# A change to a kernel

A Trainium2 kernel in raw Bass. Each change is traced through the code before it is run; then its result is given, and at the end why.

## The inputs

From the reference program:

~~~python
D_MODEL = 2048
BATCH = 1
SEQ = 256
DEPTH = 2
CHUNK = 64
EPS = 1e-6
A_BLOCK = 128
A_GROUPS = 4
A_WIDTH = D_MODEL // 2
A_GROUP_DIM = A_WIDTH // A_GROUPS
B_WINDOWS = (2, 4, 8, 16)
B_GROUPS = len(B_WINDOWS)
B_WIDTH = D_MODEL // 2
B_GROUP_DIM = B_WIDTH // B_GROUPS
EVEN_IN = 2 * A_WIDTH + B_WIDTH
EVEN_MIX = A_WIDTH + B_WIDTH
C_HEADS = 16
C_HEAD_DIM = 128
C_WIDTH = C_HEADS * C_HEAD_DIM
Q_BLOCK = 128
ODD_IN = 3 * C_WIDTH + C_HEADS
D_FF = 5632
CONV_WIDTH = 3
N_EVEN = (DEPTH + 1) // 2
N_ODD = DEPTH // 2
kernel_name = 'hybrid_gmlp_pool_fox_encoder'
_drawn_inputs = setup_inputs
def setup_inputs(seed: int = 0) -> dict:
    key = jax.random.key(seed)
    ks = jax.random.split(key, 20)
    f32 = jnp.float32
    def nrm(k, shape, scale):
        return jax.random.normal(k, shape, f32) * scale
    return {
        'x': nrm(ks[0], (BATCH, SEQ, D_MODEL), 1.0),
        'norm_mix_g': 1.0 + nrm(ks[1], (DEPTH, D_MODEL), 0.05),
        'norm_ffn_g': 1.0 + nrm(ks[2], (DEPTH, D_MODEL), 0.05),
        'final_norm_g': 1.0 + nrm(ks[3], (D_MODEL,), 0.05),
        'w_in_even': nrm(ks[4], (N_EVEN, D_MODEL, EVEN_IN), D_MODEL ** -0.5),
        'ln_v_g': 1.0 + nrm(ks[5], (N_EVEN, A_GROUPS, A_GROUP_DIM), 0.05),
        'ln_v_b': nrm(ks[6], (N_EVEN, A_GROUPS, A_GROUP_DIM), 0.02),
        'w_spatial': nrm(ks[7], (N_EVEN, A_GROUPS, A_BLOCK, A_BLOCK), A_BLOCK ** -0.5),
        'b_spatial': 1.0 + nrm(ks[8], (N_EVEN, A_GROUPS, A_BLOCK), 0.1),
        'w_pool': nrm(ks[9], (N_EVEN, B_GROUPS, B_GROUP_DIM, B_GROUP_DIM), B_GROUP_DIM ** -0.5),
        'pool_scale': 1.0 + nrm(ks[10], (N_EVEN, B_WIDTH), 0.1),
        'w_out_even': nrm(ks[11], (N_EVEN, EVEN_MIX, D_MODEL), EVEN_MIX ** -0.5),
        'w_in_odd': nrm(ks[12], (N_ODD, D_MODEL, ODD_IN), D_MODEL ** -0.5),
        'b_forget': jax.random.uniform(ks[13], (N_ODD, C_HEADS), f32, 1.0, 5.0),
        'w_out_odd': nrm(ks[14], (N_ODD, C_WIDTH, D_MODEL), C_WIDTH ** -0.5),
        'w_up': nrm(ks[15], (DEPTH, D_MODEL, 2 * D_FF), D_MODEL ** -0.5),
        'conv_w': nrm(ks[16], (DEPTH, CONV_WIDTH, 2 * D_FF), CONV_WIDTH ** -0.5),
        'conv_b': nrm(ks[17], (DEPTH, 2 * D_FF), 0.02),
        'w_down': nrm(ks[18], (DEPTH, D_FF, D_MODEL), D_FF ** -0.5),
    }
def setup_inputs(seed=0):
    import zlib
    import numpy as np
    out = dict(_drawn_inputs(seed))
    spreads = {}
    factors = {'ln_v_g': 3.074, 'ln_v_b': 7.312, 'conv_b': 3.409}
    for name, (base, spread) in spreads.items():
        noise = np.random.default_rng([zlib.crc32(name.encode()), seed]).standard_normal(out[name].shape)
        drawn = base * np.exp(spread * noise) if base else spread * noise
        out[name] = __import__('jax').numpy.asarray(drawn.astype(out[name].dtype))
    for name, factor in factors.items():
        out[name] = (out[name] * factor).astype(out[name].dtype)
    return out
~~~

## The kernel

This version passes the check below. Parts that the changes do not touch are left out, as marked.

~~~python
from contextlib import ExitStack
import concourse.bass as bass
from concourse import mybir
ALU = mybir.AluOpType
ACT = mybir.ActivationFunctionType
F32 = mybir.dt.float32
F32R = mybir.dt.float32r
AX_X = mybir.AxisListType.X
P = 128
RING = 4
LEAD = 3
PIECE = 2048
KC = 16
TOK = 256
# ... lines 15 to 20 left out
def build(nc, x_in, norm_mix_g, norm_ffn_g, final_norm_g, w_in_even, ln_v_g, ln_v_b, w_spatial,
# ... lines 22 to 25 left out
    HEADS = b_forget.shape[1]
# ... lines 27 to 62 left out
    with ExitStack() as ctx:
        def sb(name, shape, dt=F32):
            return ctx.enter_context(nc.sbuf_tensor(name, shape, dt))
        def sem(name):
            return ctx.enter_context(nc.semaphore(name))
        psT = ctx.enter_context(nc.psum_tensor("ps_turned", [P, 4, 512], F32))
        psA = ctx.enter_context(nc.psum_tensor("ps_straight", [P, 4, 512], F32))
        x = sb("x", [P, 2, D])
        H = sb("h_split", [P, KC, 2 * TOK], F32R)
        Y = sb("y_split", [P, KC, 2 * TOK], F32R)
        raw = sb("w_raw", [P, RING, PIECE])
        wh = sb("w_high", [P, RING, PIECE], F32R)
        wl = sb("w_low", [P, RING, PIECE], F32R)
# ... lines 76 to 82 left out
        small = sb("small", [P, 160])
        causal = sb("causal", [P, P])
        work = sb("work", [P, 5760])
        ssq = small[:, 0:8].rearrange("p (t n) -> p t n", t=2)
        ms, sd, rr, nt = (small[:, 8 + 2 * i:10 + 2 * i] for i in range(4))
        rstd = small[:, 16:18]
        vsum, vmu, vsq, vvar, vsd, vrr, vnt = (small[:, 24 + 8 * i:32 + 8 * i] for i in range(7))
# ... lines 90 to 95 stand in the diff
        rows = work[0:88, 5184:5312]
        conv_rows = work[0:2 * FT, 2048:3072].rearrange("p (l j c) -> p l j c", l=2, j=4)
        WT = work[:, 2048:2560].rearrange("p (g t) -> p g t", g=AG)
        WTsum = work[:, 2560:3072].rearrange("p (g t) -> p g t", g=AG)
        bs = work[:, 3072:3584].rearrange("p (g t) -> p g t", g=AG)
        pp, pa, pb = (work[:, 4096 + 544 * i:4640 + 544 * i].rearrange("p (m t) -> p m t", m=2) for i in range(3))
# ... lines 102 to 121 left out
        final_g = work[:, 0:2048]
        scaled = raw[:, 0:2, :]
        s_raw = [sem(f"raw_landed{i}") for i in range(RING)]
        s_x = [sem(f"x_landed{i}") for i in range(4)]
        s_gains = sem("mixer_gains_landed")
        s_rows = sem("rows_landed")
        s_conv = sem("conv_rows_landed")
        s_sp = sem("spatial_landed")
        s_bs = sem("spatial_bias_landed")
        s_wf = sem("forget_weights_landed")
        s_fg = sem("final_gain_landed")
# ... lines 133 to 141 stand in the diff
        s_vec = sem("vectors_turned")
        s_cols = sem("columns_ready")
        s_spT = sem("spatial_turned")
        s_WT = sem("spatial_weights_ready")
        s_wsum = sem("spatial_sums_done")
# ... lines 147 to 149 left out
        s_turn_hi = sem("turned_high")
        s_turned = sem("h_ready")
# ... lines 152 to 208 left out
        s_last = sem("last_sums_done")
        s_xlast = sem("last_sums_added")
        s_sqlast = sem("last_squares_summed")
# ... lines 212 to 216 left out
        s_out = sem("out_stored")
        s_vc = sem("vector_chain")
        s_ac = sem("scalar_chain")
        def quad(w, q, c):
            return w[:, 4 * q:4 * q + 4, 512 * c:512 * c + 512]
        def half(w, k, c):
            return w[:, 8 * k:8 * k + 8, c:c + 256]
        def turned_bank(s, n, kk):
            ps, b = (psA, 0) if n == 3 and s in (1, 3) else (psT, 2 * (n % 2))
            return ps[:, b + kk // 2, TOK * (kk % 2):TOK * (kk % 2) + TOK]
        block = ctx.enter_context(nc.Block())
        @block.sync
        def _(sp):
            def load(c, src, r=0):
                if not (isinstance(r, int) and c < RING):
                    sp.wait_ge(s_low, at(c - RING + 1, 12, r))
                kk = src.shape[1]
                sp.dma_start(raw[:, c % RING, :].rearrange("p (k n) -> p k n", k=kk), src)\
                    .then_inc(s_raw[c % RING], 16)
            for c in range(2):
                for q in range(4):
                    if c == 0 and q == 0:
# ... lines 239 to 246 stand in the diff
                        sp.dma_start(x[:, :, 512 * q:512 * q + 512], X_IN[:, :, 512 * q:512 * q + 512])\
                            .then_inc(s_x[q], 16)
                    load(N_V0 + 4 * c + q, quad(W_IN0, q, 2 + c))
                if c == 0:
                    sp.dma_start(rows[32:64, :], norm_ffn_g.rearrange("l (m p) -> (l m) p", p=P)).then_inc(s_rows, 16)
                    sp.dma_start(rows[64:72, :], pool_scale[0].rearrange("(m p) -> m p", p=P)).then_inc(s_rows, 16)
                    sp.dma_start(rows[72:80, :], ln_v_g[0].rearrange("g (m p) -> (g m) p", p=P)).then_inc(s_rows, 16)
                    sp.dma_start(rows[80:88, :], ln_v_b[0].rearrange("g (m p) -> (g m) p", p=P)).then_inc(s_rows, 16)
                    for l in range(2):
                        sp.dma_start(conv_rows[:, l, 0:3, :], conv_w[l].rearrange("j (m p) -> m j p", p=P)).then_inc(s_conv, 16)
                        sp.dma_start(conv_rows[:, l, 3, :], conv_b[l].rearrange("(m p) -> m p", p=P)).then_inc(s_conv, 16)
                    sp.dma_start(w_sp, w_spatial[0].rearrange("g t s -> t g s")).then_inc(s_sp, 16)
                    sp.dma_start(bs, b_spatial[0:1, :, :].to_broadcast([P, AG, P])).then_inc(s_bs, 16)
# ... lines 260 to 267 left out
            for n, (c, q) in enumerate(OUT0_ORDER):
                load(N_OUT0 + n, quad(W_OUT0, q, c))
            def load_ffn(l):
                B = N_FFN[l]
                def panels(c, g, pair, r=0):
                    for j, first in enumerate((0, FF)):
                        for k in range(2):
                            col = value(sp, at(512 * g + 256 * pair + first, 512, r))
                            load(c + 2 * j + k, W_UP[l][:, 8 * k:8 * k + 8, bass.ds(col, 256)], r)
                def down(c, g, r=0):
                    row = value(sp, at(4 * g, 4, r))
# ... lines 279 to 284 left out
                with sp.Fori(0, NG - 2) as r:
# ... lines 286 to 293 left out
            def load_heads(r):
                first = N_MIX1 - 12
                col = value(sp, at(2 * D - 512, 512, r))
                for q in range(4):
                    load(first + q, W_IN1[:, 4 * q:4 * q + 4, bass.ds(col, 512)], r)
                for pair in range(2):
                    for j in range(2):
                        col = value(sp, at(256 * pair + D * j - 512, 512, r))
                        for k in range(2):
                            load(first + 4 + 4 * pair + 2 * j + k, W_IN1[:, 8 * k:8 * k + 8, bass.ds(col, 256)], r)
            with sp.Fori(1, 5) as r:
                load_heads(r)
            for n, (c, q) in enumerate(OUT1_ORDER):
                load(N_OUT1 + n, quad(W_OUT1, q, c))
            load_ffn(1)
            for t in range(2):
                for h in range(2):
                    sp.wait_ge(s_fin0, 2 * t + h + 1)
                    sp.dma_start(OUT[:, t, 640 * h:640 * h + 640], scaled[:, t, 640 * h:640 * h + 640]).then_inc(s_out, 16)
            sp.wait_ge(s_out, 96)
        @block.gpsimd
        def _(pool):
# ... lines 316 to 338 left out
            def bias_tile(m, r=0):
# ... lines 340 to 346 left out
                for h in range(2):
                    ins = pool.tensor_tensor(diagonal[:, h], diagonal[:, h], causal[:, :].unsqueeze(1).to_broadcast([P, 2, P]), ALU.add)
# ... lines 349 to 353 left out
        def _(a):
            def fenced(ins, s, count):
                ins.then_inc(s, 1)
                a.wait_ge(s, count)
            chain = [0]
            def link(ins):
                chain[0] += 1
                fenced(ins, s_ac, chain[0])
            def high(c, r=0):
# ... lines 363 to 365 left out
                a.wait_ge(s_raw[s], at(16 * (c // RING + 1), 16 * 12 // RING, r))
                if not (isinstance(r, int) and c < RING):
                    a.wait_ge(s_used, at(c - RING + 1, 12, r))
                a.activation(wh[:, s, :], raw[:, s, :], ACT.Copy).then_inc(s_high, 1)
            def copy_low_half(q, slot, c, r=0, bank=None):
# ... lines 371 to 374 left out
                src = psT[:, 2 * slot:2 * slot + 2, TOK:] if bank is None else psA[:, bank:bank + 2, TOK:]
                fenced(a.activation(spare, src, ACT.Copy), s_spare, at(q + 1, 4, r))
            def squares(s, n):
# ... lines 378 to 385 left out
                for t in range(2):
                    ins = a.activation(spare.rearrange("p m t -> p (m t)"), x[:, t, 512 * n:512 * n + 512], ACT.Square,
                                       accum_out=ssq[:, t, n:n + 1])
                    if t == 0:
                        link(ins)
                fenced(ins, s_sq, 4 * s + n + 1)
            def turned_high(s, n):
                if s == 0 and n == 0:
                    a.wait_ge(s_turn_a, 1)
                else:
# ... lines 396 to 405 stand in the diff
                a.wait_ge(s_ms, s + 1)
                fenced(a.activation(sd, ms, ACT.Sqrt), s_sd, s + 1)
            a.dma_start(rows[0:32, :], norm_mix_g.rearrange("l (m p) -> (l m) p", p=P)).then_inc(s_gains, 16)
            a.wait_ge(s_const, 3)
            link(a.activation(small[:, 136:152], ones[:, 0:16], ACT.Square))
# ... lines 411 to 417 stand in the diff
                if n < LEAD:
                    high(n)
            def gelu_v(c):
                a.wait_ge(s_used, N_V0 + 4 * c + 4)
                if c == 0:
                    a.wait_ge(s_diag, 1)
                for t in range(2):
                    for g in range(2):
                        i = 4 * t + 2 * c + g
                        ins = a.activation(z[:, t, 512 * c + GD * g:512 * c + GD * g + GD],
                                           psA[:, 2 * c + t, GD * g:GD * g + GD], ACT.Gelu,
                                           scale=rstd[:, t:t + 1], accum_out=vsum[:, i:i + 1])
                fenced(ins, s_z, c + 1)
            def z_squares(t):
                a.wait_ge(s_mu, 1)
                for g in range(AG):
                    i = 4 * t + g
                    ins = a.activation(pb[:, 0, 0:GD], z[:, t, GD * g:GD * g + GD], ACT.Square,
                                       bias=vmu[:, i:i + 1], accum_out=vsq[:, i:i + 1])
                    if g < AG - 1:
                        link(ins)
                fenced(ins, s_zsq, t + 1)
            def pooled_high(j):
                a.wait_ge(s_p, j + 1)
                fenced(a.activation(Y[:, 2 * j:2 * j + 2, 0:TOK], pa[:, :, 16:], ACT.Copy), s_phi, j + 1)
            def yb_high(j):
                a.wait_ge(s_added, Q_WPOOL + j + 1)
                for m in range(2):
                    i = 2 * j + m
                    ins = a.activation(Y[:, 8 + i, 0:TOK], wp_sum[j % 2][:, m, :], ACT.Copy, scale=cols[:, 64 + i:65 + i])
# ... lines 448 to 451 left out
            def ya_high(j):
# ... lines 453 to 455 left out
                fenced(a.activation(Y[:, 2 * j:2 * j + 2, 0:TOK], ub, ACT.Copy), s_yahi, j + 1)
            for n in range(N_OUT0 + 16):
# ... lines 458 to 480 left out
                if n in (N_WPOOL - 1, N_WPOOL):
                    for j in (0, 1) if n < N_WPOOL else (2, 3):
                        if j < 3:
                            a.wait_ge(s_wp, j + 1)
                        copy_low_half(Q_WPOOL + j, 0, n if j == 3 else None, bank=2 * (j % 2))
# ... lines 486 to 516 left out
            def ffn(l):
# ... lines 518 to 553 left out
                for k in range(16):
# ... lines 555 to 580 left out
                    if k == 10 and l == 1:
                        a.wait_ge(s_actlo, 4 * NG)
                        a.dma_start(final_g, final_norm_g.unsqueeze(0).to_broadcast([P, D])).then_inc(s_fg, 16)
# ... lines 584 to 588 left out
            def head_exp(hh, r=0):
                a.wait_ge(s_mx, at(hh + 1, 4, r))
                a.activation(probs[:, 0:P], probs[:, 0:P], ACT.Exp, bias=nmax[:, 0:1], accum_out=rsum[:, 0:1])
                fenced(a.activation(probs[:, P:3 * P], probs[:, P:3 * P], ACT.Exp, bias=nmax[:, 1:2],
                                    accum_out=rsum[:, 1:2]), s_exp, at(hh + 1, 4, r))
            def head_probsT(hh, bank, r=0):
# ... lines 595 to 597 left out
                fenced(a.activation(probsT, bank[:, 0:3 * P], ACT.Copy), s_ptc, at(hh + 1, 4, r))
            def head_high(hh, bank, r=0):
                a.wait_ge(s_att, at(hh + 1, 4, r))
                fenced(a.activation(Y[:, bass.ds(at(hh, 4, r), 1), 0:TOK].rearrange("p a t -> p (a t)"), bank[:, 0:TOK],
                                    ACT.Copy), s_atthi, at(hh + 1, 4, r))
            def heads_of_group(first, r=0):
                c = N_MIX1 + 12 * first
                for k in range(12):
# ... lines 606 to 611 left out
                    if first == 0 and k == 2:
                        a.wait_ge(s_f, 1)
                        fenced(a.activation(fT, psA[0:2 * HEADS, 2, :], ACT.Copy), s_fT, 1)
                    if first == 0 and k == 3:
                        a.wait_ge(s_fl, 1)
                        link(a.activation(fe, fe, ACT.Exp))
                        fenced(a.activation(fe, fe, ACT.Ln, bias=1.0), s_fe, 1)
                    if first and k in (0, 2, 4):
                        head_probsT(hh - 3 + k // 2, psA[:, 3, :], r)
                    if first and k in (1, 3, 5):
                        head_high(hh - 3 + k // 2, psA[:, 3, :], r)
                    if k == 10:
                        head_probsT(hh, psA[:, 3, :], r)
                    if k == 11:
                        head_high(hh, psA[:, 3, :], r)
                    high(c + k + LEAD, r)
                    if k == 5:
# ... lines 629 to 633 left out
                        for t in range(2):
                            ins = a.activation(v[:, t, :], psA[:, t, :], ACT.Copy, scale=rstd[:, t:t + 1])
# ... lines 636 to 646 left out
            OB, PB, O14 = psT[:, 3, :], psT[:, 3, :], psT[:, 1, :]
            for k in range(16):
                if k == 0:
                    head_probsT(13, psA[:, 3, :])
# ... lines 651 to 657 left out
                    turned_high(3, {8: 0, 9: 1, 13: 2}[k])
                high(N_OUT1 + k + LEAD)
                if k in (1, 3):
                    head_exp(14 + k // 2)
                if k in (7, 8, 12):
# ... lines 663 to 672 stand in the diff
            def finish(t):
                a.wait_ge(s_final, t + 1)
                fenced(a.activation(scaled[:, t, 1280:D], scaled[:, t, 1280:D], ACT.Copy, scale=rstd[:, t:t + 1]),
                       s_fin1, t + 1)
                a.dma_start(OUT[:, t, 1280:D], scaled[:, t, 1280:D]).then_inc(s_out, 16)
# ... lines 678 to 687 left out
        def _(ve):
            def fenced(ins, s, count):
                ins.then_inc(s, 1)
                ve.wait_ge(s, count)
            chain = {"n": 0, "r": 0, "step": 0}
            def link(ins):
                chain["n"] += 1
                fenced(ins, s_vc, at(chain["n"], chain["step"], chain["r"]))
            def low(c, r=0):
# ... lines 697 to 699 left out
                ve.wait_ge(s_high, at(c + 1, 12, r))
                if not (isinstance(r, int) and c < RING):
                    ve.wait_ge(s_used, at(c - RING + 1, 12, r))
                ve.tensor_tensor(wl[:, s, :], raw[:, s, :], wh[:, s, :].bitcast(F32), ALU.subtract).then_inc(s_low, 1)
            def add_halves(to, q, slot, r=0, bank=None):
                ve.wait_ge(s_spare, at(q + 1, 4, r))
                src = psT[:, 2 * slot:2 * slot + 2, 0:TOK] if bank is None else psA[:, bank:bank + 2, 0:TOK]
                fenced(ve.tensor_tensor(to, src, spare, ALU.add), s_added, at(q + 1, 4, r))
            def per_token(ap, factor):
                return ve.tensor_tensor(ap, ap, factor.unsqueeze(1).to_broadcast([P, 2, TOK]), ALU.mult)
            def split_low(y, src, high_done, count, signal):
                ve.wait_ge(high_done, count)
                fenced(ve.tensor_tensor(Y[:, y:y + 2, TOK:], src, Y[:, y:y + 2, 0:TOK].bitcast(F32), ALU.subtract),
                       signal, count)
# ... lines 714 to 729 stand in the diff
                for t in range(2):
                    xc = x[:, t, 512 * n:512 * n + 512]
                    ins = ve.tensor_tensor(xc, xc, psA[:, 2 * (i % 2) + t, :], ALU.add)
                fenced(ins, s_xadd, at(i + 1, 4, r))
            def mean_square(s):
                ve.wait_ge(s_sq, 4 * s + 4)
                link(ve.tensor_reduce(ms, ssq, AX_X, ALU.add))
                fenced(ve.tensor_scalar(ms, ms, 1.0 / D, EPS, ALU.mult, ALU.add), s_ms, s + 1)
            def refined_rsqrt(out_, var, root_, y, t, last=None, count=1):
                link(ve.reciprocal(y, root_))
                link(ve.tensor_tensor(t, y, y, ALU.mult))
                link(ve.tensor_tensor(t, t, var, ALU.mult))
                link(ve.tensor_scalar(t, t, -0.5, 1.5, ALU.mult, ALU.add))
                ins = ve.tensor_tensor(out_, y, t, ALU.mult)
                if last is None:
                    link(ins)
                else:
                    fenced(ins, last, count)
            def spread_rstd(s):
                ve.wait_ge(s_sd, s + 1)
                refined_rsqrt(rstd, ms, sd, rr, nt)
                for t in range(2):
                    ins = ve.tensor_scalar(diag[:, t, :], ident[:, :], rstd[:, t:t + 1], None, ALU.mult)
                fenced(ins, s_diag, s + 1)
            def take_rstd(s):
                ve.wait_ge(s_bc, s + 1)
                bank = psA[:, 3, :] if s else psT[:, 1, :]
                fenced(ve.tensor_copy(rstdT[:, :], bank[:, 0:TOK]), s_rstd, s + 1)
            ve.wait_ge(s_vec, 1)
            fenced(ve.tensor_copy(cols[:, 0:32], psA[:, 2, 0:32]), s_cols, 1)
# ... lines 760 to 763 left out
            def spatial_weights():
                for l in range(2):
                    ve.wait_ge(s_vec, l + 2)
                    if l == 0:
                        link(ve.tensor_copy(cols[:, 32:88], psT[:, 2, 8 * FT + 32:8 * FT + 88]))
                    link(ve.tensor_copy(taps[:, l, :, :], psT[:, 2 + l, 0:4 * 2 * FT].rearrange("p (j m) -> p j m", j=4)))
                ve.wait_ge(s_spT, 1)
                link(ve.tensor_copy(WT, psT[:, 0, :].rearrange("p (g t) -> p g t", g=AG)))
                fenced(ve.memset(WT[64:P, :, 0:64], 0.0), s_WT, 1)
            ve.wait_ge(s_const, 4)
            def pool_windows(j):
                W = 2 << j
                add_halves(pp[:, :, 16:], Q_POOL + j, j % 2)
                link(per_token(pp[:, :, 16:], rstdT[:, :]))
                src, bufs = pp, [pb, pa] if j % 2 else [pa, pb]
                if j > 0:
                    ve.wait_ge(s_phi, j)
                for i in range(j + 1):
                    sh, dst = 1 << i, bufs[i % 2]
                    lo = 2 * sh if i < j else 16
                    link(ve.tensor_tensor(dst[:, :, lo:], src[:, :, lo:], src[:, :, lo - sh:272 - sh], ALU.add))
                    src = dst
                assert src is pa
                link(ve.tensor_tensor(pb[:, :, 16:15 + W], pa[:, :, 16:15 + W],
                                      inv_count[:, 0:W - 1].unsqueeze(1).to_broadcast([P, 2, W - 1]), ALU.mult))
                link(ve.scalar_tensor_tensor(out=pa[:, :, 16:], in0=pa[:, :, 16:], scalar=1.0 / W, in1=pp[:, :, 16:],
                                             op0=ALU.mult, op1=ALU.subtract))
                fenced(ve.tensor_tensor(pa[:, :, 16:15 + W], pb[:, :, 16:15 + W], pp[:, :, 16:15 + W], ALU.subtract),
                       s_p, j + 1)
            def yb_low(j):
                ve.wait_ge(s_ybhi, j + 1)
                for m in range(2):
                    i = 2 * j + m
                    ins = ve.scalar_tensor_tensor(out=Y[:, 8 + i, TOK:], in0=wp_sum[j % 2][:, m, :], scalar=cols[:, 64 + i:65 + i],
                                                  in1=Y[:, 8 + i, 0:TOK].bitcast(F32), op0=ALU.mult, op1=ALU.subtract)
# ... lines 799 to 990 left out
            def head_probs(hh, r=0):
                ve.wait_ge(s_exp, at(hh + 1, 4, r))
                link(ve.reciprocal(rinv, rsum))
                ve.tensor_scalar(probs[:, 0:P], probs[:, 0:P], rinv[:, 0:1], None, ALU.mult)
                fenced(ve.tensor_scalar(probs[:, P:3 * P], probs[:, P:3 * P], rinv[:, 1:2], None, ALU.mult),
                       s_pr, at(hh + 1, 4, r))
            def head_low(hh, bank, r=0):
                ve.wait_ge(s_atthi, at(hh + 1, 4, r))
                y = bass.ds(at(hh, 4, r), 1)
                fenced(ve.tensor_tensor(Y[:, y, TOK:].rearrange("p a t -> p (a t)"), bank[:, 0:TOK],
                                        Y[:, y, 0:TOK].rearrange("p a t -> p (a t)").bitcast(F32), ALU.subtract),
                       s_attlo, at(hh + 1, 4, r))
            def heads_of_group(first, r=0):
                c, hh = N_MIX1 + 12 * first, 4 * first
                for k in range(12):
# ... lines 1006 to 1010 left out
                    if first and k in (1, 3, 5):
                        head_low(hh - 3 + k // 2, psA[:, 3, :], r)
                    if first and k in (1, 3):
                        head_logits(hh - 2 + k // 2, psA[:, 2, :], r)
                        head_probs(hh - 2 + k // 2, r)
                    if k == 11:
                        head_low(hh, psA[:, 3, :], r)
                    if k in (9, 11):
                        head_logits(hh + (k - 9) // 2, psA[:, 2, :], r)
                        head_probs(hh + (k - 9) // 2, r)
                    low(c + k + LEAD, r)
                    if first == 0 and k == 1:
                        take_rstd(2)
                        link(ve.tensor_scalar(q_rstdT, rstdT[:, :], float(P) ** -0.5, None, ALU.mult))
                    if first == 0 and k == 2:
                        ve.wait_ge(s_ft, 1)
                        for t in range(2):
                            link(ve.scalar_tensor_tensor(out=fl[:, t, :], in0=psA[:, 2, 16 * t:16 * t + 16],
                                                         scalar=rstd[:, t:t + 1], in1=bf, op0=ALU.mult, op1=ALU.add))
                        fenced(ve.scalar_tensor_tensor(out=fe, in0=fl, scalar=-1.0, in1=fl, op0=ALU.mult, op1=ALU.min),
# ... lines 1031 to 1035 left out
                    if first == 0 and k == 4:
                        ve.wait_ge(s_c, 1)
                        link(ve.tensor_copy(cq, psA[:, 2, 0:32].rearrange("p (t h) -> p t h", t=2)))
                        fenced(ve.tensor_scalar(cneg, psA[0:HEADS, 3, 0:TOK], -1.0, None, ALU.mult), s_cq, 1)
# ... lines 1040 to 1048 left out
            for k in range(16):
                if k == 1:
                    head_low(13, psT[:, 1, :])
                if k in (3, 5):
                    head_low(13 + k // 2, psT[:, 3, :])
                if k in (1, 3):
                    head_logits(14 + k // 2, psT[:, 2, :])
                    head_probs(14 + k // 2)
                if k in (8, 9, 13):
                    turned_low(3, {8: 0, 9: 1, 13: 2}[k])
                low(N_OUT1 + k + LEAD)
                if k in (6, 7, 11, 15):
                    c = {6: 0, 7: 1, 11: 2, 15: 3}[k]
# ... lines 1062 to 1079 stand in the diff
                ve.wait_ge(s_sdlast, t + 1)
                refined_rsqrt(rstd[:, one], ms[:, one], sd[:, one], rr[:, one], nt[:, one], last=s_final, count=t + 1)
                for h in range(2):
                    part = scaled[:, t, 640 * h:640 * h + 640]
                    ve.tensor_scalar(part, part, rstd[:, one], None, ALU.mult).then_inc(s_fin0, 1)
            for n in range(4):
# ... lines 1086 to 1094 left out
        def _(pe):
            def turned_half(c, k, slot, acts, r=0):
                s = c % RING
                hi = wh[:, s, :].rearrange("p (k n) -> p k n", k=8)
                lo = wl[:, s, :].rearrange("p (k n) -> p k n", k=8)
                pe.wait_ge(s_high, at(c + 1, 12, r))
                for m in range(2):
                    for kk in range(8):
                        K = 8 * k + kk
                        pe.matmul(psT[:, 2 * slot + m, :], hi[:, kk, P * m:P * m + P], acts[:, K, :], start=(K == 0),
                                  stop=False, skip_group_check=True)
                pe.wait_ge(s_low, at(c + 1, 12, r))
                for m in range(2):
                    for kk in range(8):
                        K = 8 * k + kk
                        ins = pe.matmul(psT[:, 2 * slot + m, TOK:], lo[:, kk, P * m:P * m + P], acts[:, K, 0:TOK],
                                        start=False, stop=(K == KC - 1), skip_group_check=True)
                ins.then_inc(s_used, 1)
            def turned_panel(c, slot, acts, r=0):
                for k in range(2):
                    hi = wh[:, (c + k) % RING, :].rearrange("p (k n) -> p k n", k=8)
                    pe.wait_ge(s_high, at(c + k + 1, 12, r))
                    for m in range(2):
                        for kk in range(8):
                            K = 8 * k + kk
                            pe.matmul(psT[:, 2 * slot + m, :], hi[:, kk, P * m:P * m + P], acts[:, K, :],
                                      start=(K == 0), stop=False, skip_group_check=True)
                for k in range(2):
                    lo = wl[:, (c + k) % RING, :].rearrange("p (k n) -> p k n", k=8)
                    pe.wait_ge(s_low, at(c + k + 1, 12, r))
                    for m in range(2):
                        for kk in range(8):
                            K = 8 * k + kk
                            ins = pe.matmul(psT[:, 2 * slot + m, TOK:], lo[:, kk, P * m:P * m + P], acts[:, K, 0:TOK],
                                            start=False, stop=(K == KC - 1), skip_group_check=True)
                    ins.then_inc(s_used, 1)
            def straight_quad(c, slot, acts, k0, first, last, r=0):
                s = c % RING
                hi = wh[:, s, :].rearrange("p (k n) -> p k n", k=4)
                lo = wl[:, s, :].rearrange("p (k n) -> p k n", k=4)
                def product(t, kk, weights, al, begin, end):
                    a0 = P * t + (TOK if al else 0)
                    return pe.matmul(psA[:, 2 * slot + t, :], acts[:, k0 + kk, a0:a0 + P], weights[:, kk, :],
                                     start=begin, stop=end)
                pe.wait_ge(s_high, at(c + 1, 12, r))
# ... lines 1140 to 1144 left out
                for t in range(2):
                    for kk in range(4):
                        ins = product(t, kk, lo, False, False, last and kk == 3)
                ins.then_inc(s_used, 1)
            def transpose_x(s, n):
# ... lines 1150 to 1153 left out
                            pe.wait_ge(s_attlo, HEADS)
                else:
                    pe.wait_ge(s_turned, 4 * s + n - 1)
                if s:
                    pe.wait_ge(s_xadd, X_READY[s] + n + 1)
# ... lines 1159 to 1166 stand in the diff
                                           x[:, t, 512 * n + P * kk:512 * n + P * kk + P], ident[:, :])
                ins.then_inc(s_turn, 1)
            def spread(s):
                pe.wait_ge(s_diag, s + 1)
                bank = psA[:, 3, :] if s else psT[:, 1, :]
                for t in range(2):
                    ins = pe.matmul(bank[:, P * t:P * t + P], ones[:, :], diag[:, t, :], start=(t == 0), stop=True,
                                    skip_group_check=True)
                ins.then_inc(s_bc, 1)
            def warm(count):
                for _ in range(count):
                    pe.matmul(psA[:, 3, 0:P], ident[:, :], ones[:, :], start=True, stop=True)
            def first_quad():
                hi = wh[:, 0, :].rearrange("p (k n) -> p k n", k=4)
                lo = wl[:, 0, :].rearrange("p (k n) -> p k n", k=4)
                for kk in range(4):
# ... lines 1183 to 1191 stand in the diff
                            pe.matmul(psA[:, t, :], H[:, kk, al + P * t:al + P * t + P], hi[:, kk, :],
                                      start=(kk == 0 and al == 0), stop=False)
                pe.wait_ge(s_low, 1)
                for t in range(2):
                    for kk in range(4):
                        ins = pe.matmul(psA[:, t, :], H[:, kk, P * t:P * t + P], lo[:, kk, :], start=False, stop=False)
                ins.then_inc(s_used, 1)
            pe.wait_ge(s_const, 3)
            warm(6)
# ... lines 1201 to 1207 stand in the diff
                    if n == 0:
                        first_quad()
                    else:
                        if c == 0:
                            pe.wait_ge(s_turned, q + 1)
# ... lines 1213 to 1215 left out
                    if n == 3:
                        pe.wait_ge(s_rows, 16 * 4)
                        pe.transpose(psT[:, 2, 8 * FT:8 * FT + 88], rows, ident[0:88, 0:88])
                        pe.wait_ge(s_conv, 16 * 4)
                        for l in range(2):
                            for j in range(4):
                                ins = pe.transpose(psT[:, 2 + l, 2 * FT * j:2 * FT * j + 2 * FT], conv_rows[:, l, j, :],
# ... lines 1223 to 1225 left out
                        for g in range(AG):
                            ins = pe.transpose(psT[:, 0, P * g:P * g + P], w_sp[:, g, :], ident[:, :])
# ... lines 1228 to 1230 left out
                    if n == 6:
                        pe.wait_ge(s_WT, 1)
                        pe.matmul(psT[:, 0, :], ones[:, :], WT.rearrange("p g t -> p (g t)"), start=True, stop=True)\
# ... lines 1234 to 1240 left out
            def pool_product(g):
                s = N_WPOOL % RING
                hi = wh[:, s, :].rearrange("p (k n) -> p k n", k=8)
                lo = wl[:, s, :].rearrange("p (k n) -> p k n", k=8)
# ... lines 1245 to 1250 left out
                for m in range(2):
                    bank = psA[:, 2 * (g % 2) + m, :]
                    for kk in range(2):
                        K = 2 * g + kk
                        pe.matmul(bank, hi[:, K, P * m:P * m + P], Y[:, K, :], start=(kk == 0), stop=False,
                                  skip_group_check=True)
                        ins = pe.matmul(bank[:, TOK:], lo[:, K, P * m:P * m + P], Y[:, K, 0:TOK], start=False,
                                        stop=(kk == 1), skip_group_check=True)
                ins.then_inc(s_wp if g < 3 else s_used, 1)
            for j in range(4):
# ... lines 1261 to 1267 left out
                if j == 1:
                    pe.wait_ge(s_zn, 1)
                    pe.wait_ge(s_added, Q_WPOOL + 4)
                    for g in range(AG):
                        for m in range(2):
                            for b in range(2):
                                c0 = TOK * m + P * b
                                ins = pe.matmul(psA[:, g, c0:c0 + P], z[:, b, GD * g + P * m:GD * g + P * m + P],
                                                WT[:, g, :], start=(c0 == 0), stop=True, skip_group_check=True)
                    ins.then_inc(s_gate, 1)
            for n, (c, q) in enumerate(OUT0_ORDER):
# ... lines 1279 to 1284 left out
                straight_quad(N_OUT0 + n, c % 2, Y, 4 * q, n % 4 == 0, n % 4 == 3)
# ... lines 1286 to 1292 left out
            def down(l, g, c, r=0, frm=0, transposes=False):
# ... lines 1294 to 1297 left out
                for n in range(4):
                    i = A_FFN[l] + 4 * g + n
                    pe.wait_ge(s_xadd, at(i - 1, 4, r))
                    straight_quad(c + n, n % 2, Y, 4 * frm, True, True, r)
                    if transposes and n >= 1:
                        transpose_x(2, n - 1)
            def last_down(c):
                pe.wait_ge(s_actlo, 4 * NG)
                pe.wait_ge(s_added, Q_FFN[1] + 4 * NG)
                for t in range(2):
                    for n in range(4):
                        if t == 0 and n % 2 == 0:
                            pe.wait_ge(s_xadd, A_FFN[1] + 4 * (NG - 2) + 3 + n // 2)
                        bank, s = (psT if t else psA)[:, n, :], (c + n) % RING
                        hi = wh[:, s, :].rearrange("p (k n) -> p k n", k=4)
                        lo = wl[:, s, :].rearrange("p (k n) -> p k n", k=4)
                        if t == 0:
                            pe.wait_ge(s_high, c + n + 1)
                        for kk in range(4):
                            a0 = P * t
                            pe.matmul(bank, Y[:, 4 + kk, a0:a0 + P], hi[:, kk, :], start=(kk == 0), stop=False)
# ... lines 1319 to 1327 stand in the diff
                turned_half(B, 0, 0, H)
                transpose_x(s, 3)
                turned_half(B + 1, 0, 1, H)
                pe.wait_ge(s_turned, 4 * s + 4)
                turned_half(B + 2, 1, 0, H)
                spread(s)
# ... lines 1334 to 1351 left out
            def scores(hh, bank, group, r=0):
# ... lines 1353 to 1360 left out
                pe.matmul(bank[:, 0:P], qT[:, m, 0:P], kT[:, m, 0:P], start=True, stop=True, skip_group_check=True)
                pe.matmul(bank[:, P:3 * P], qT[:, m, P:TOK], kT[:, m, :], start=False, stop=True,
                          skip_group_check=True).then_inc(s_sc, 1)
            def turn_probs(hh, bank, r=0):
# ... lines 1365 to 1367 left out
                for b in range(3):
                    ins = pe.transpose(bank[:, P * b:P * b + P], probs[:, P * b:P * b + P], ident[:, :])
                ins.then_inc(s_pt, 1)
            def attend(hh, bank, group, r=0):
# ... lines 1372 to 1374 left out
                pe.matmul(bank[:, 0:TOK], v[:, 0, f:f + P], probsT[:, 0:TOK], start=True, stop=False,
                          skip_group_check=True)
                pe.matmul(bank[:, P:TOK], v[:, 1, f:f + P], probsT[:, TOK:3 * P], start=False, stop=True,
                          skip_group_check=True).then_inc(s_att, 1)
            def forget_sums():
                pe.wait_ge(s_wfs, 2)
                pe.wait_ge(s_turned, 12)
                for k in range(KC):
                    ins = pe.matmul(psA[0:2 * HEADS, 2, :], wf_split[:, k, :], H[:, k, :], start=(k == 0),
                                    stop=(k == KC - 1))
                ins.then_inc(s_f, 1)
            def turn_forget_sums():
                pe.wait_ge(s_fT, 1)
                pe.wait_ge(s_wfs, 3)
                for t in range(2):
                    for part in range(2):
                        c0 = TOK * part + P * t
                        ins = pe.matmul(psA[:, 2, HEADS * t:HEADS * t + HEADS], fT[:, c0:c0 + P],
                                        both_parts, start=(part == 0), stop=(part == 1),
                                        skip_group_check=True)
                ins.then_inc(s_ft, 1)
            def cumulate():
                pe.wait_ge(s_lf, 1)
                pe.wait_ge(s_const, 6)
                c0, c1 = psA[:, 2, 0:HEADS], psA[:, 2, HEADS:2 * HEADS]
# ... lines 1400 to 1407 left out
            def heads_of_group(first, r=0):
                c, hh = N_MIX1 + 12 * first, 4 * first
                for k in range(12):
                    if k < 4:
                        if first == 0:
                            pe.wait_ge(s_turned, 8 + k + 1)
# ... lines 1414 to 1418 left out
                    else:
                        j = (k - 4) // 2
                        q = Q_MIX1 + 4 * first + j
                        if k % 2 == 0:
                            if first or j >= 2:
                                pe.wait_ge(s_added, at(q - 1, 4, r))
                            else:
                                pe.wait_ge(s_turned, 12)
# ... lines 1427 to 1492 left out
~~~

## The check

Each version is built for the chip and then run in the instruction-level simulator with its race detector on. The run must end, and the outputs must be finite and agree with the reference within bounds. A version can fail by a data race, a semaphore race, a deadlock, NaN or inf, wrong values, a read of memory that it has not written, or a refusal by the build. The simulator fills memory that was never written with NaN and refuses most reads of bytes that still belong to an earlier tile. The race detector takes semaphore waits and drains, with what follows from them, as order. Queue order serves between TensorE's matmuls and transposes, except in the row-tile case below; on another engine it does not order a compute instruction's write after an earlier compute instruction's read, whatever the distance. It also counts as data races, when nothing orders them, two engines on one PSUM bank and 32-partition quadrant, reads included; two matmuls from different row tiles of one tiling mode into one bank and quadrant; and two Pool instructions in which different Q7 cores both read or both write the same 16 partitions, the cores being counted from each operand's start partition. A wait on an engine's compute instruction covers its earlier compute instructions. Most reads of SBUF or PSUM bytes last written under another tensor's name are refused, padding included.

## Change 1, to the kernel above

~~~diff
--- before.py
+++ after.py
@@ -90,6 +90,9 @@
         rmax, nmax, rsum, rinv = (small[:, 80 + 2 * i:82 + 2 * i] for i in range(4))
         cq = small[:, 88:120].rearrange("p (t h) -> p t h", t=2)
         inv_count = small[:, 120:136]
+        last_ssq = small[:, 24:33]
+        LAST_PARTS = [[[(512 * n, 512 * n + 512)] for n in range(4)] for t in range(2)]
+        LAST_PARTS[1][3] = [(1536, 1792), (1792, 2048)]
         both_parts = small[0:2 * HEADS, 136:136 + HEADS]
         spare = work[:, 3584:4096].rearrange("p (m t) -> p m t", m=2)
         z = work[:, 0:2048].rearrange("p (t d) -> p t d", t=2)
@@ -133,9 +136,11 @@
         s_high = sem("high_ready")
         s_x_a = sem("first_half_of_x_chunk0_landed")
         s_raw_a = sem("first_half_of_piece0_landed")
-        s_high_a = sem("first_half_of_piece0_high")
-        s_turn_a = sem("first_half_of_chunk0_turned")
-        s_turned_a = sem("first_half_of_chunk0_h_ready")
+        s_high_a = sem("first_quarter_of_piece0_high")
+        s_high_b = sem("middle_quarters_of_piece0_high")
+        s_turn_a = sem("first_quarters_of_chunk0_turned")
+        s_turn_hi_a = sem("first_quarter_of_chunk0_high")
+        s_turned_a = sem("first_quarters_of_chunk0_h_ready")
         s_low = sem("low_ready")
         s_used = sem("piece_used")
         s_const = sem("constants_ready")
@@ -239,8 +244,8 @@
                         piece0 = raw[:, 0, :].rearrange("p (k n) -> p k n", k=4)
                         src = quad(W_IN0, 0, 2)
                         sp.dma_start(x[:, :, 0:256], X_IN[:, :, 0:256]).then_inc(s_x_a, 16)
+                        sp.dma_start(piece0[:, 0:2, :], src[:, 0:2, :]).then_inc(s_raw_a, 16)
                         sp.dma_start(x[:, :, 256:512], X_IN[:, :, 256:512]).then_inc(s_x[0], 16)
-                        sp.dma_start(piece0[:, 0:2, :], src[:, 0:2, :]).then_inc(s_raw_a, 16)
                         sp.dma_start(piece0[:, 2:4, :], src[:, 2:4, :]).then_inc(s_raw[0], 16)
                         continue
                     if c == 0:
@@ -396,10 +401,16 @@
                     a.wait_ge(s_turn, 4 * s + n + 1)
                 for kk in range(4):
                     k = 4 * n + kk
+                    if s == 0 and n == 0 and kk == 1:
+                        a.wait_ge(s_turn_a, 2)
                     if s == 0 and n == 0 and kk == 2:
+                        a.wait_ge(s_raw_a, 16)
+                        a.activation(wh[:, 0, 0:512], raw[:, 0, 0:512], ACT.Copy).then_inc(s_high_a, 1)
                         a.wait_ge(s_turn, 1)
                     ins = a.activation(H[:, k, 0:TOK], turned_bank(s, n, kk),
                                        ACT.Copy, scale=cols[:, GAIN[s] + k:GAIN[s] + k + 1])
+                    if s == 0 and n == 0 and kk == 0:
+                        ins.then_inc(s_turn_hi_a, 1)
                     if kk % 2:
                         fenced(ins, s_turn_hi, 8 * s + 2 * n + kk // 2 + 1)
             def root(s):
@@ -411,7 +422,7 @@
             a.wait_ge(s_cols, 1)
             turned_high(0, 0)
             a.wait_ge(s_raw[0], 16)
-            a.activation(wh[:, 0, PIECE // 2:], raw[:, 0, PIECE // 2:], ACT.Copy).then_inc(s_high, 1)
+            a.activation(wh[:, 0, 1536:], raw[:, 0, 1536:], ACT.Copy).then_inc(s_high, 1)
             squares(0, 0)
             for n in range(1, 4):
                 turned_high(0, n)
@@ -663,10 +674,11 @@
                     squares(3, {7: 0, 8: 1, 12: 2}[k])
             ffn(1)
             def last_square(t, n):
-                i = 4 * t + n
-                a.wait_ge(s_xlast, i + 1)
-                fenced(a.activation(spare.rearrange("p m t -> p (m t)"), x[:, t, 512 * n:512 * n + 512], ACT.Square,
-                                    accum_out=ssq[:, t, n:n + 1]), s_sqlast, i + 1)
+                for h, (c0, c1) in enumerate(LAST_PARTS[t][n]):
+                    i = 4 * t + n + h
+                    a.wait_ge(s_xlast, i + 1)
+                    fenced(a.activation(spare.rearrange("p m t -> p (m t)")[:, 0:c1 - c0], x[:, t, c0:c1], ACT.Square,
+                                        accum_out=last_ssq[:, i:i + 1]), s_sqlast, i + 1)
             def last_root(t):
                 a.wait_ge(s_mslast, t + 1)
                 fenced(a.activation(sd[:, t:t + 1], ms[:, t:t + 1], ACT.Sqrt), s_sdlast, t + 1)
@@ -714,16 +726,24 @@
             def turned_low(s, n):
                 for kk in range(4):
                     k = 4 * n + kk
-                    if kk % 2 == 0:
+                    if s == 0 and n == 0 and kk < 2:
+                        if kk == 0:
+                            ve.wait_ge(s_turn_hi_a, 1)
+                        else:
+                            ve.wait_ge(s_turn_hi, 1)
+                    elif kk % 2 == 0:
                         ve.wait_ge(s_turn_hi, 8 * s + 2 * n + kk // 2 + 1)
                     ins = ve.scalar_tensor_tensor(
                         out=H[:, k, TOK:], in0=turned_bank(s, n, kk),
                         scalar=cols[:, GAIN[s] + k:GAIN[s] + k + 1], in1=H[:, k, 0:TOK].bitcast(F32),
                         op0=ALU.mult, op1=ALU.subtract)
+                    if s == 0 and n == 0 and kk < 2:
+                        ins.then_inc(s_turned_a, 1)
                     if s == 0 and n == 0 and kk == 1:
-                        ins.then_inc(s_turned_a, 1)
                         ve.wait_ge(s_raw_a, 16)
-                        fenced(ve.tensor_copy(wh[:, 0, 0:PIECE // 2], raw[:, 0, 0:PIECE // 2]), s_high_a, 1)
+                        fenced(ve.tensor_copy(wh[:, 0, 512:1024], raw[:, 0, 512:1024]), s_high_b, 1)
+                        ve.wait_ge(s_raw[0], 16)
+                        fenced(ve.tensor_copy(wh[:, 0, 1024:1536], raw[:, 0, 1024:1536]), s_high_b, 2)
                 fenced(ins, s_turned, 4 * s + n + 1)
             def add_to_x(i, n, c, r=0):
                 ve.wait_ge(s_used, at(c + 1, 12, r))
@@ -1062,18 +1082,20 @@
                     add_to_x(A_OUT1 + c, c, N_OUT1 + k)
             ffn(1)
             def last_add(t, n):
-                i = 4 * t + n
-                ve.wait_ge(s_last, i + 1)
-                xc = x[:, t, 512 * n:512 * n + 512]
-                fenced(ve.tensor_tensor(xc, xc, (psT if t else psA)[:, n, :], ALU.add), s_xlast, i + 1)
-                if i == 0:
+                for h, (c0, c1) in enumerate(LAST_PARTS[t][n]):
+                    i = 4 * t + n + h
+                    ve.wait_ge(s_last, i + 1)
+                    fenced(ve.tensor_tensor(x[:, t, c0:c1], x[:, t, c0:c1], (psT if t else psA)[:, n, c0 - 512 * n:c1 - 512 * n],
+                                            ALU.add), s_xlast, i + 1)
+                if t == n == 0:
                     ve.wait_ge(s_fg, 16)
-                ins = ve.tensor_tensor(scaled[:, t, 512 * n:512 * n + 512], xc, final_g[:, 512 * n:512 * n + 512], ALU.mult)
+                cols_n = slice(512 * n, 512 * n + 512)
+                ins = ve.tensor_tensor(scaled[:, t, cols_n], x[:, t, cols_n], final_g[:, cols_n], ALU.mult)
                 if n == 3:
                     link(ins)
             def last_mean_square(t):
-                ve.wait_ge(s_sqlast, 4 * t + 4)
-                link(ve.tensor_reduce(ms[:, t:t + 1], ssq[:, t, :], AX_X, ALU.add))
+                ve.wait_ge(s_sqlast, 9 if t else 4)
+                link(ve.tensor_reduce(ms[:, t:t + 1], last_ssq[:, 4:9] if t else last_ssq[:, 0:4], AX_X, ALU.add))
                 fenced(ve.tensor_scalar(ms[:, t:t + 1], ms[:, t:t + 1], 1.0 / D, EPS, ALU.mult, ALU.add), s_mslast, t + 1)
             def finish(t):
                 one = slice(t, t + 1)
@@ -1159,8 +1181,10 @@
                 else:
                     pe.wait_ge(s_x_a if n == 0 else s_x[n], 16)
                 for kk in range(4):
+                    if s == 0 and n == 0 and kk in (1, 2):
+                        ins.then_inc(s_turn_a, 1)
                     if s == 0 and n == 0 and kk == 2:
-                        ins.then_inc(s_turn_a, 1)
+                        warm(6)
                         pe.wait_ge(s_x[0], 16)
                     for t in range(2):
                         ins = pe.transpose(turned_bank(s, n, kk)[:, P * t:P * t + P],
@@ -1183,9 +1207,14 @@
                     if kk == 0:
                         pe.wait_ge(s_turned_a, 1)
                         pe.wait_ge(s_high_a, 1)
+                    if kk == 1:
+                        pe.wait_ge(s_turned_a, 2)
+                        pe.wait_ge(s_high_b, 1)
                     if kk == 2:
+                        pe.wait_ge(s_turned, 1)
+                        pe.wait_ge(s_high_b, 2)
+                    if kk == 3:
                         transpose_x(0, 1)
-                        pe.wait_ge(s_turned, 1)
                         pe.wait_ge(s_high, 1)
                     for t in range(2):
                         for al in (0, TOK):
@@ -1201,7 +1230,6 @@
             pe.wait_ge(s_gains, 16)
             pe.transpose(psA[:, 2, 0:32], rows[0:32, :], ident[0:32, 0:32]).then_inc(s_vec, 1)
             transpose_x(0, 0)
-            warm(5)
             for c in range(2):
                 for q in range(4):
                     n = N_V0 + 4 * c + q
@@ -1319,9 +1347,11 @@
                             pe.matmul(bank, Y[:, 4 + kk, TOK + a0:TOK + a0 + P], hi[:, kk, :], start=False, stop=False)
                         if t == 0:
                             pe.wait_ge(s_low, c + n + 1)
-                        for kk in range(4):
-                            ins = pe.matmul(bank, Y[:, 4 + kk, P * t:P * t + P], lo[:, kk, :], start=False, stop=(kk == 3))
-                        ins.then_inc(s_last, 1)
+                        for c0, c1 in [(0, 256), (256, 512)] if t == 1 and n == 3 else [(0, 512)]:
+                            for kk in range(4):
+                                ins = pe.matmul(bank[:, c0:c1], Y[:, 4 + kk, P * t:P * t + P], lo[:, kk, c0:c1],
+                                                start=False, stop=(kk == 3), skip_group_check=True)
+                            ins.then_inc(s_last, 1)
             def ffn(l):
                 B, s = N_FFN[l], 1 + 2 * l
                 pe.wait_ge(s_turned, 4 * s + 3)
~~~

### Trace

1. The hunks, in order.
- Adds `last_ssq = small[:, 24:33]` and `LAST_PARTS`, with part [1][3] split in two.
- Adds semaphores `s_high_b`, `s_turn_hi_a`.
- SP: the `s_raw_a` load moves before the `s_x[0]` load.
- ACT `turned_high(0,0)`: waits `s_turn_a>=2` at kk=1, copies `wh[:,0,0:512]` at kk=2 (`s_high_a`), increments `s_turn_hi_a` at kk=0.
- ACT: the `s_high` copy shrinks to `wh[:,0,1536:]`.
- ACT `last_square`: loops over parts, accumulates into `last_ssq`.
- DVE `turned_low(0,0)`: kk=0 waits `s_turn_hi_a`, kk=1 waits `s_turn_hi>=1`; both increment `s_turned_a`; copies `wh[:,0,512:1024]` and `1024:1536` (`s_high_b`).
- DVE `last_add`, `last_mean_square`: parts, counts up to 9.
- PE `transpose_x(0,0)`: `s_turn_a` incremented at kk=1 and kk=2; `warm(6)` at kk=2 on `psA[:,3,0:P]`.
- PE `first_quad`: waits per kk; `transpose_x(0,1)` moves to kk=3.
- PE: `warm(5)` removed.
- PE `last_down`: for t=1, n=3 the low products split into columns 0:256 and 256:512 of `psT[:,3,:]`, each incrementing `s_last`.

2. Banks of chunk 0. `turned_bank(0,0,kk)` has `ps, b = (psT, 0)` and returns `ps[:, b + kk // 2, TOK*(kk%2) : +TOK]`. So kk=0 is psT bank 0, columns 0:256; kk=1 is psT bank 0, columns 256:512; kk=2 and kk=3 are bank 1. All span 128 partitions, hence all four quadrants.

3. PE counts in `transpose_x(0,0)`. At the top of kk=1, `ins` is the t=1 transpose of kk=0: `s_turn_a` becomes 1. At the top of kk=2, `ins` is the t=1 transpose of kk=1: `s_turn_a` becomes 2. Between them the PE has no wait: the two kk=1 transposes need only `s_x_a`, already waited on at the start. `s_turn` becomes 1 after kk=3.

4. Does ACT's kk=0 read meet the PE's kk=1 writes? `turned_high(0,0)` begins `a.wait_ge(s_turn_a, 1)`, then reads `psT[:,0,0:256]`. The earlier ACT wait `s_cols>=1` follows from `s_vec>=1`, the transpose of `rows[0:32]`, which precedes `transpose_x(0,0)` on the PE and so covers nothing of it. `s_turn_a>=1` now covers only kk=0's transposes; in the passing code it covered kk=1's too, since the increment stood at kk=2. The wait for 2 is placed at `kk == 1`, after the kk=0 activation. The kk=1 transposes write `psT[:,0,256:512]` and wait on nothing from ACT. The Trainium skill, "PSUM — Partial Sum Buffer", states that two engines on one bank and quadrant collide even at disjoint columns, and that guarding must be by bank and quadrant. A TensorE write and a ScalarE read of bank 0 are unordered both ways. The detector judges by waits, not timing, so this is a data race on every schedule.

5. Does DVE's kk=0 read meet ACT's kk=1 read? DVE kk=0 waits `s_turn_hi_a>=1`, set by ACT's kk=0 activation, and reads `psT[:,0,0:256]`. ACT goes on to kk=1 after `s_turn_a>=2` only, reading `psT[:,0,256:512]`, with no wait on `s_turned_a`. Reads against reads count. The DVE read is also not ordered after the PE's kk=1 transposes, as its chain reaches only `s_turn_a>=1`. A second and third conflict on bank 0.

6. DVE kk=1 waits `s_turn_hi>=1`, the fenced ACT kk=1 activation (count 8·0+0+0+1 = 1), which followed `s_turn_a>=2`; bank 0 is then quiet. kk=2 waits `s_turn_hi>=2` (0+0+1+1), after ACT kk=3, so bank 1 passes PE, ACT, DVE in order through `s_turn>=1`.

7. Piece 0 of `wh`. Writers: 0:512 ACT (`s_raw_a`, `s_high_a`=1), 512:1024 DVE (`s_raw_a`, `s_high_b`=1), 1024:1536 DVE (`s_raw[0]`, `s_high_b`=2), 1536:2048 ACT (`s_raw[0]`, `s_high`=1). `s_raw_a` covers `piece0[:,0:2,:]` = 0:1024, `s_raw[0]` covers 1024:2048. `first_quad` reads `hi[:,kk,:]`, 512 wide, after `s_high_a`, `s_high_b>=1`, `s_high_b>=2`, `s_high>=1` for kk=0..3: each quarter matches. H[:,0] needs `s_turned_a>=1`, H[:,1] needs 2, H[:,2:4] need `s_turned>=1`, waited at kk=2. `low(0)` waits `s_high>=1`, which covers both ACT copies; the DVE copies are fenced. The dtypes (F32 into F32R) are those of the copies being split.

8. Cycle at the start? PE kk=2 of `first_quad` needs `s_turned>=1`, from DVE kk=3, which needs ACT kk=3, which needs `s_turn>=1` and `s_raw_a`; all come before `first_quad`. `transpose_x(0,1)` now precedes `s_high>=1`, which ACT gives before `turned_high(0,1)`. No cycle appears. `warm(6)` writes psA bank 3 while DVE reads psA bank 2 for `cols`: different banks. The removed `warm(5)` held no wait. The DMA swap keeps each semaphore with its own transfer.

9. Tail counts. `s_last` reaches 1..7 for i=0..6 (t=0, n=0..3; t=1, n=0..2), then 8 after columns 0:256 and 9 after 256:512. `last_add(1,3)`: h=0, i=7, waits 8, reads `psT[:,3,0:256]`; h=1, i=8, waits 9, reads `psT[:,3,256:512]`. `s_xlast` and `s_sqlast` follow to 9; `last_mean_square(1)` waits 9 and sums `last_ssq[:,4:9]`, five parts covering 2048 columns; t=0 sums 0:4. Every summed column is written by an `accum_out`.

10. Does the h=0 add meet the PE? After the increment to 8 the PE issues four matmuls into `bank[:,256:512]` of psT bank 3 without waiting on `s_xlast`. DVE, released at 8, reads columns 0:256 of the same bank. Same bank, all quadrants, unordered: another certain conflict, at the end of the run.

11. `last_ssq` lies over `vsum` (24:32) and `vmu[:,0]` (32), slices of the same tensor `small`. Their printed uses belong to layer 0; the remaining readers are in lines left out. The split low matmuls use `start=False` onto columns set by the high products, so the sums accumulate correctly.

12. Weighing. The counts close and no cycle was found. Four unordered pairs remain on shared PSUM banks. First met is step 4: the kk=1 transposes into psT bank 0 against ACT's kk=0 read under `s_turn_a>=1`, certain on every schedule. Step 5's ACT-read/DVE-read and PE/DVE pairs on bank 0 follow at once, and step 10's conflict on psT bank 3 comes last. The forecast is a data race, reported as a PSUM bank conflict in the first chunk.

Verdict before the run: it fails with a data race (chance of passing: 3 in 100).

### Result

The version failed with a data race.

~~~text
PsumBankConflict: PSUM bank conflict (core 0): Activation READ(ps_turned) and the earlier PE WRITE(ps_turned) both use PSUM bank 0, partitions 0-31, and nothing orders them: the earlier instruction is PE instruction #11 and engine Activation is only synchronized with PE instructions through #9.
Prior Instruction I-4606 :  PE Matmult out=[dt.float32@ps_turned_set+384:[[2048, 128], [1, 128]]] in=[dt.float32@ident_set:[[128, 128], [1, 128]], dt.float32@x_set+2176:[[4096, 128], [1, 128]]] start_tensor_calc=True stop_tensor_calc=True is_transpose=True tile_size=(128, 128) tile_position=(0, 0)  update:S[first_quarters_of_chunk0_turned]++1
Current Instruction I-685 : ACT Activation wait:S[first_quarters_of_chunk0_turned]>=1 out=[dt.float32r@h_split_set:[[8192, 128], [1, 256]]] in=[dt.float32@ps_turned_set:[[2048, 128], [1, 256]], 0, dt.float32@feature_columns_set:[[88, 128], [1, 1]], 0] func=ActivationFunctionType.Copy  update:S[first_quarter_of_chunk0_high]++1
~~~

## Trying a fix

Step 4 already found this fault. ACT's kk=0 activation reads `ps_turned` bank 0 under `s_turn_a>=1`, synchronized through PE #9, while PE #11, the kk=1, t=1 transpose at +384, belongs to the second increment. Steps 5 and 10 name bank slips, for which the patch uses separate banks too.

~~~diff
--- before.py
+++ after.py
@@ -228,6 +228,10 @@
             return w[:, 8 * k:8 * k + 8, c:c + 256]
         def turned_bank(s, n, kk):
+            if s == 0 and n == 0 and kk == 1:
+                return psT[:, 2, TOK:]
             ps, b = (psA, 0) if n == 3 and s in (1, 3) else (psT, 2 * (n % 2))
             return ps[:, b + kk // 2, TOK * (kk % 2):TOK * (kk % 2) + TOK]
+        def last_bank(t, n, h):
+            return psA[:, 0, :] if h else (psT if t else psA)[:, n, :]
         block = ctx.enter_context(nc.Block())
         @block.sync
@@ -1086,5 +1090,5 @@
                     i = 4 * t + n + h
                     ve.wait_ge(s_last, i + 1)
-                    fenced(ve.tensor_tensor(x[:, t, c0:c1], x[:, t, c0:c1], (psT if t else psA)[:, n, c0 - 512 * n:c1 - 512 * n],
+                    fenced(ve.tensor_tensor(x[:, t, c0:c1], x[:, t, c0:c1], last_bank(t, n, h)[:, c0 - 512 * n:c1 - 512 * n],
                                             ALU.add), s_xlast, i + 1)
                 if t == n == 0:
@@ -1337,19 +1341,24 @@
                         if t == 0 and n % 2 == 0:
                             pe.wait_ge(s_xadd, A_FFN[1] + 4 * (NG - 2) + 3 + n // 2)
-                        bank, s = (psT if t else psA)[:, n, :], (c + n) % RING
+                        s = (c + n) % RING
+                        parts = [(last_bank(t, n, h)[:, c0 - 512 * n:c1 - 512 * n], c0 - 512 * n, c1 - 512 * n)
+                                 for h, (c0, c1) in enumerate(LAST_PARTS[t][n])]
                         hi = wh[:, s, :].rearrange("p (k n) -> p k n", k=4)
                         lo = wl[:, s, :].rearrange("p (k n) -> p k n", k=4)
                         if t == 0:
                             pe.wait_ge(s_high, c + n + 1)
-                        for kk in range(4):
-                            a0 = P * t
-                            pe.matmul(bank, Y[:, 4 + kk, a0:a0 + P], hi[:, kk, :], start=(kk == 0), stop=False)
-                            pe.matmul(bank, Y[:, 4 + kk, TOK + a0:TOK + a0 + P], hi[:, kk, :], start=False, stop=False)
+                        a0 = P * t
+                        for h, (bank, c0, c1) in enumerate(parts):
+                            if h:
+                                pe.wait_ge(s_xlast, 1)
+                            for kk in range(4):
+                                pe.matmul(bank, Y[:, 4 + kk, a0:a0 + P], hi[:, kk, c0:c1], start=(kk == 0), stop=False)
+                                pe.matmul(bank, Y[:, 4 + kk, TOK + a0:TOK + a0 + P], hi[:, kk, c0:c1], start=False, stop=False)
                         if t == 0:
                             pe.wait_ge(s_low, c + n + 1)
-                        for c0, c1 in [(0, 256), (256, 512)] if t == 1 and n == 3 else [(0, 512)]:
+                        for bank, c0, c1 in parts:
                             for kk in range(4):
-                                ins = pe.matmul(bank[:, c0:c1], Y[:, 4 + kk, P * t:P * t + P], lo[:, kk, c0:c1],
-                                                start=False, stop=(kk == 3), skip_group_check=True)
+                                ins = pe.matmul(bank, Y[:, 4 + kk, a0:a0 + P], lo[:, kk, c0:c1], start=False,
+                                                stop=(kk == 3))
                             ins.then_inc(s_last, 1)
             def ffn(l):
~~~

Chunk 0's kk=1 moves to psT bank 2, which `transpose_x(0, 1)` reuses only after `s_turned>=1`. The last 256 columns go to psA bank 0 after `s_xlast>=1`, so psT bank 3 is quiet once `s_last` is 8; that wait needs only `s_last>=1`, so no cycle is visible. Each half has its own complete accumulation group, so the skipped group check is not needed. The left-out order of the tail adds and other users of those banks is the remaining risk. Chance of passing: 85 in 100.

The patched version passed the check.

The run confirms that the patched version passes the check; it was not run on a chip. It cures the fault: the kk=1 transposes and the last 256 columns now lie in other banks than the parts released before them, and both early releases stay. Neither of the two moves was tested alone. It gives up whole-width high products for t=1, n=3, and their second half waits for `s_xlast`. "needs only `s_last>=1`" is too narrow: `last_add(0, 0)` also follows `ffn(1)` in VectorE's queue.

## Why change 1 failed

The rule comes from the check and from the Trainium skill, "PSUM — Partial Sum Buffer": two engines on one bank and quadrant collide even at disjoint columns, so a semaphore has to guard by bank and quadrant, not by column. In the earlier kernel the single increment stood at kk=2 and covered both halves of the bank.

On a chip, an overlap in time raises `PSUM_COLLISION` with status 1004 and can return wrong reads (not run).

The trace in hindsight. Step 4 decided it, naming the reported pair. Step 5's VectorE conflicts on bank 0 go unreported, as the run stopped earlier; the patched version removes them by moving kk=1 to psT bank 2. Step 10's conflict on psT bank 3 was not reported either; the patched version keeps the column split but puts its second half in psA bank 0. Step 11 rested on left-out readers of `vsum` and `vmu`; the pass shows no fault there. The waits and copies of steps 7 and 8 are unchanged, so the pass supports them, in the simulator only.

To carry over. When a producer's semaphore increment is moved earlier to release part of a PSUM result, check whether the part released and the part still being written lie in the same bank and quadrant; disjoint columns do not separate two engines.
